# A change to a kernel

A Trainium2 kernel in raw Bass. Each change is traced through the code before it is run; then its result is given, and at the end why.

## The inputs

From the reference program:

~~~python
D_MODEL = 1024
BATCH = 1
SEQ = 512
DEPTH = 2
DEC_BATCH = 8
DEC_SEQ = 4
PAST_LEN = 2048
PAGE_SIZE = 128
N_MIXERS = 2
N_LRU_LAYERS = (DEPTH + 1) // 2
N_SWA_LAYERS = DEPTH // 2
D_RNN = D_MODEL
LRU_BLOCKS = 8
LRU_BLOCK = D_RNN // LRU_BLOCKS
CONV_W = 4
LRU_C = 8.0
N_HEADS = 16
HEAD_DIM = 64
N_KV_HEADS = 2
GROUP = N_HEADS // N_KV_HEADS
WINDOW = 128
BLK = WINDOW
QKV_DIM = (N_HEADS + 2 * N_KV_HEADS) * HEAD_DIM
D_FF = 4 * D_MODEL
ALPHA = (2.0 * DEPTH) ** 0.25
BETA = (8.0 * DEPTH) ** -0.25
LN_EPS = 1e-5
kernel_name = 'hybrid_rglru_swa_sink_decoder_step'
~~~

The reference program's inputs, by name, type and shape:

~~~text
x_prompt: float32 [1, 512, 1024]
x_sample: float32 [8, 4, 1024]
state_lru_h: float32 [1, 8, 1024]
state_lru_conv: float32 [1, 8, 3, 1024]
cache_swa_k: float32 [1, 8, 128, 2, 64]
cache_swa_v: float32 [1, 8, 128, 2, 64]
lru_w_x: float32 [1, 1024, 1024]
lru_b_x: float32 [1, 1024]
lru_w_y: float32 [1, 1024, 1024]
lru_b_y: float32 [1, 1024]
lru_conv_w: float32 [1, 4, 1024]
lru_conv_b: float32 [1, 1024]
lru_w_ga: float32 [1, 8, 128, 128]
lru_b_ga: float32 [1, 8, 128]
lru_w_gi: float32 [1, 8, 128, 128]
lru_b_gi: float32 [1, 8, 128]
lru_lam: float32 [1, 1024]
lru_w_out: float32 [1, 1024, 1024]
lru_b_out: float32 [1, 1024]
swa_w_qkv: float32 [1, 1024, 1280]
swa_b_qkv: float32 [1, 1280]
swa_sinks: float32 [1, 16]
swa_w_o: float32 [1, 1024, 1024]
swa_b_o: float32 [1, 1024]
mlp_w_up: float32 [2, 1024, 4096]
mlp_w_down: float32 [2, 4096, 1024]
ln1_g: float32 [2, 1024]
ln1_b: float32 [2, 1024]
ln2_g: float32 [2, 1024]
ln2_b: float32 [2, 1024]
~~~

## The kernel

This version passes the check below. Parts that the changes do not touch are left out, as marked.

~~~python
import numpy as np
import concourse.bass as bass
from concourse import mybir
from contextlib import ExitStack
F32 = mybir.dt.float32
F32R = mybir.dt.float32r
ALU = mybir.AluOpType
ACT = mybir.ActivationFunctionType
AX = mybir.AxisListType
D = 1024
SEQ, DEC_B, DEC_T = 512, 8, 4
NS = DEC_B * DEC_T
# ... lines 13 to 24 left out
HW = TOK - 256
# ... lines 26 to 38 left out
TILES = (0, 1, 2, 4, 5, 6, 3, 7, 8, 12, 9, 16, 13, 10, 14, 11, 15)
DEC = TILES.index(16)
# ... lines 41 to 46 left out
def build(nc, xp_t, xs_t, vec, w_y, w_x, w_ga, w_gi, w_out, w_qkv, w_o, w_up, w_down,
          ck_t, cache_k, cache_v, y_t, small, k_p, v_p, k_s, v_s):
    ctx = ExitStack()
    with ctx:
# ... lines 51 to 80 left out
        th_r = place("th_r", [128, 2, HW], F32)
# ... lines 82 to 90 left out
        mean = place("mean", [128, HW], F32, t_at["th_r"])
        rstd = place("rstd", [128, HW], F32, t_at["th_r"] + 4 * HW)
# ... lines 93 to 100 left out
        raw_b = place("raw_b", [128, 4, HW], F32, t_at["sq"])
# ... lines 102 to 109 left out
        s2_hi = place("s2_hi", [128, 4, HW], F32R, t_at["gate_hi"])
        s2_lo = place("s2_lo", [128, 4, HW], F32R, t_at["gate_hi"] + 4 * HW * 4)
# ... lines 112 to 140 left out
        s_unit = sem("unit_done")
        s_evA, s_evV = sem("read_by_scalar"), sem("read_by_vector")
# ... lines 143 to 149 left out
        s_scan, s_p = sem("scan_done"), sem("product_ready")
        s_phi, s_plo = sem("product_hi_done"), sem("product_lo_done")
        s_gelu = sem("last_gelu_done")
# ... lines 153 to 167 left out
        s_pv, s_ohi, s_olo = sem("values_done"), sem("mixed_hi"), sem("mixed_lo")
# ... lines 169 to 182 left out
        mark = {}
        special = {}
        def plan(name, who, banks=()):
            mark[name] = len(reader)
# ... lines 187 to 213 left out
        def chunk_unit(l, c, at):
            if c == 0:
                return mark[("first", l)] + at
            if c < CHUNKS - 1:
                return mark[("loop", l)] + 32 * (c - 1) + at
            return mark[("last", l)] + at if at < 13 else mark[("last_rest", l)] + at - 13
# ... lines 220 to 228 left out
        def unit_of(name, L, h, m):
            if name == "down":
                return down_unit(L // 2, CHUNKS - 1, h, m)
            if h == 0:
                return mark[(name, L, 0)] + m
            return mark[(name, L, 1, 0)] + m if m < ahead(L) else mark[(name, L, 1, 1)] + m - ahead(L)
# ... lines 235 to 239 left out
        ab = [(mark[("qkv", 0, 0)] + k) % BANKS for k in range(BANKS)]
# ... lines 241 to 246 left out
        def qkv_unit(g, h, t):
            return mark[("qkv", 1, 1, 2)] + t - 2 if (g, h) == (1, 1) and t >= 2 else mark[("qkv", g, h)] + t
# ... lines 249 to 251 left out
        def read_by(n, who):
            return sum(1 for r in reader[:n] if r == who)
# ... lines 254 to 324 left out
        for p in range(4):
            frees(("pair", p), mark[("y", 2 * p + 1)] + 2)
# ... lines 327 to 337 left out
        def next_jobs(s):
            p, h = s // 2, s % 2
            j = (job_at[("pair", p + 1)] if p < 3 else job_at[("o", 0, 0)])[0]
            return range(j, j + 2) if h == 0 else range(j + 2, j + (5 if p < 3 else 4))
# ... lines 342 to 351 left out
        def mixed_now(o):
            return () if o in (0, 1, DEC) else (o - 1,) if o < 9 else (o - 1, o) if o in (9, DEC + 1) else (o,)
# ... lines 354 to 478 left out
        def _(act):
# ... lines 480 to 485 left out
            def split(js):
                for j in js:
                    hi, _, raw = split_targets(j)
                    kind, w = jobs[j]
                    act.wait_ge(s_arrived[where[j][0]], where[j][1])
                    if kind == "w" and w >= SLOTS:
                        act.wait_ge(s_unit, free_at[w - SLOTS])
                    if kind == "g" and j >= 14:
                        act.wait_ge(s_unit, mark[("gate", 2 * ((j - 4) // 5) - 3)] + 4)
                    A(hi, raw, ACT.Copy).then_inc(s_whi, 1)
# ... lines 496 to 526 left out
            def chain_gates(s):
                p, (_, n) = s // 2, HALF[s % 2]
                m0 = mark[("gate", s)]
                if s >= 1:
                    act.wait_ge(s_p, s)
                for t in range(2):
                    m = 2 * p + t
                    A(th_r[:, t, :n], unit(m0 + 2 * t)[:, :n], ACT.Tanh, bias=dv[:, 0, m:m + 1], scale=0.5)\
                        .then_inc(s_evA, 1)
                    A(th_g[:, t, :n], unit(m0 + 2 * t + 1)[:, :n], ACT.Tanh, bias=dv[:, 1, m:m + 1], scale=0.5)\
                        .then_inc(s_evA, 1)
                act.wait_ge(s_evA, read_by(m0 + 4, "A"))
            def chain_decay(s):
                p, (_, n) = s // 2, HALF[s % 2]
                for t in range(2):
                    m = 2 * p + t
                    last = ordered(A(decay[:, t, :n], th_r[:, t, :n], ACT.Exp, bias=dv[:, 2, m:m + 1],
                                     scale=dv[:, 2, m:m + 1]))
                act.wait_ge(s_seqA, last)
                for t in range(2):
                    m = 2 * p + t
                    last = ordered(A(th_r[:, t, :n], th_r[:, t, :n], ACT.Tanh, bias=dv[:, 3, m:m + 1],
                                     scale=dv[:, 3, m:m + 1]))
                return last
            def chain_root(s, last):
                _, n = HALF[s % 2]
                act.wait_ge(s_seqA, last)
                A(th_r[:, :, :n], th_r[:, :, :n], ACT.Sqrt).then_inc(s_root, 1)
            def chain_hi(s):
                p, (c0, n) = s // 2, HALF[s % 2]
                act.wait_ge(s_p, s + 1)
                A(m_hi[:, 2 * p:2 * p + 2, c0:c0 + n], z[:, s % 2, :, :n], ACT.Copy).then_inc(s_phi, 1)
            def copy_u(s, t):
                p, h = s // 2, s % 2
                n = HALF[h][1]
                src = unit(mark[("x", s)] + t)
# ... lines 563 to 565 left out
                A(u[:, t, 3:3 + 256], src[:, 0:256], ACT.Identity, bias=V("b_x", 2 * p + t)).then_inc(s_evA, 1)
            def gelu(s, t):
                p, (_, n) = s // 2, HALF[s % 2]
                A(z[:, s % 2, t, :n], unit(mark[("y", s)] + t)[:, :n], ACT.Gelu_apprx_tanh,
                  bias=V("b_y", 2 * p + t)).then_inc(s_evA, 1)
            def gelu_in(t):
                A(z[:, 1, t, :], unit(mark[("y", 7)] + t)[:, :HW], ACT.Identity, bias=V("b_y", 6 + t))\
                    .then_inc(s_evA, 1)
            for s in range(8):
# ... lines 575 to 580 left out
                if s:
                    split(next_jobs(s)[:1])
                copy_u(s, 1)
                if s == 0:
                    x_split(1)
                    split([4])
                    split(next_jobs(s)[:1])
# ... lines 588 to 594 left out
                if h == 1 and s < 7:
                    split(next_jobs(s)[1:2])
# ... lines 597 to 602 left out
                if s >= 1:
                    act.wait_ge(s_unit, mark[("gate", s - 1)] + 4)
# ... lines 605 to 613 left out
                split(next_jobs(s)[1 + h:])
            split(next_jobs(7)[1:])
# ... lines 616 to 621 left out
            def square(L, h, m):
                c0, n = HALF[h]
                pos = tile_pos(L, h, m)
                act.wait_ge(s_evV, read_by(unit_of("down" if L % 2 else "o", L, h, m) + 1, "V"))
# ... lines 626 to 631 left out
            act.wait_ge(s_evA, read_by(mark[("y", 7)] + 2, "A"))
            A(z[:, 1, :, :HW], z[:, 1, :, :HW], ACT.Gelu_apprx_tanh).then_inc(s_gelu, 1)
# ... lines 634 to 636 left out
            def norm_stats(L, h):
                _, n = HALF[h]
                m0 = mark[("ln", L, h)]
# ... lines 640 to 642 left out
                A(mean[:, :n], unit(m0)[:, :n], ACT.Copy).then_inc(s_evA, 1)
# ... lines 644 to 676 left out
            def up(l, q, c=0, i=0):
# ... lines 678 to 682 left out
                A(relu[:, q % 2, :n], bank[:, n0 % BANKS, :n], ACT.Relu).then_inc(s_evA, 1)
                act.wait_ge(s_evA, i * 8 + read_by(n0 + 1, "A"))
# ... lines 685 to 688 left out
            def keep(l, c, i, p, t, dst):
                n0 = chunk_unit(l, c, p + t)
                act.wait_ge(s_unit, i * 32 + (n0 + 1))
                A(dst, psum(l, c, p, t)[:, 0:dst.shape[1]], ACT.Copy).then_inc(s_evA, 1)
# ... lines 693 to 696 left out
            def chunk(l, c, i=0):
# ... lines 698 to 702 left out
                if c == 1:
                    token_sum(l, 4, s4_hi[:, :, :], raw_b[:, :, 0:256])
# ... lines 705 to 725 left out
                A(h21[:, :, :], bank[:, b0:b0 + 2, 0:HW], ACT.Relu).then_inc(s_evA, 1)
# ... lines 727 to 742 left out
            def mlp(l):
# ... lines 744 to 756 left out
                token_sum(l, 2, s2_hi[:, :, :], raw_b[:, :, :])
# ... lines 758 to 797 left out
            def qkv(g, h, ts=range(4)):
                c0, n = HALF[h]
                for t in ts:
                    i = 4 * g + t
                    src = unit(qkv_unit(g, h, t))[:, :n]
                    if i < 2:
                        A((k_t if i == 0 else v_t)[:, c0:c0 + n], src, ACT.Identity, bias=V("b_qkv", i))\
                            .then_inc(s_evA, 1)
                    else:
# ... lines 807 to 810 left out
                        A(q_tile(i - 2)[:, c0:c0 + 256], src[:, 0:256], ACT.Identity, bias=bq, scale=HD ** -0.5)\
                            .then_inc(s_evA, 1)
# ... lines 813 to 862 left out
            for o in range(2, 17):
# ... lines 864 to 872 left out
                if o == DEC:
# ... lines 874 to 876 left out
                for v in mixed_now(o):
# ... lines 878 to 891 left out
        def _(dve):
# ... lines 893 to 898 left out
            def split(js):
                for j in js:
                    hi, lo, raw = split_targets(j)
                    dve.wait_ge(s_whi, j + 1)
                    vt.tensor_tensor(lo, raw, hi.bitcast(F32), ALU.subtract).then_inc(s_wlo, 1)
# ... lines 904 to 926 left out
            def token_sums_12(l):
# ... lines 928 to 932 left out
                vt.tensor_copy(raw_b[:, :, 256:HW], raw_a[:, :, 256:HW]).then_inc(s_seqV, 1)
                ordered(vt.tensor_tensor(raw_b[:, :, 0:256], raw_a[:, :, 0:256], hi, ALU.subtract))
                vt.tensor_tensor(raw_b[:, :, 0:256], raw_b[:, :, 0:256], lo, ALU.subtract).then_inc(s_ssum, 1)
# ... lines 936 to 945 left out
            def token_sum_4(l):
                hi, lo = halves(4)
                dve.wait_ge(s_slo, 4 * l + 2)
                ordered(vt.tensor_tensor(raw_b[:, :, 0:256], hi, raw_b[:, :, 0:256], ALU.subtract))
                vt.tensor_tensor(raw_b[:, :, 0:256], raw_b[:, :, 0:256], lo, ALU.add).then_inc(s_ssum, 1)
            def token_lo(l, n, lo, hi, raw):
                dve.wait_ge(s_shi, 4 * l + n)
                vt.tensor_tensor(lo, raw, hi.bitcast(F32), ALU.subtract).then_inc(s_slo, 1)
# ... lines 954 to 971 left out
            def derive_in():
                lam = V("lam", 0, KT)
                ordered(vt.tensor_scalar(tiny[:, 0, :], lam, -1.0, None, ALU.mult))
                vt.tensor_tensor(tiny[:, 1, :], tiny[:, 0, :], lam, ALU.max).then_inc(s_sp, 1)
                vt.tensor_scalar(dv[:, 0, :], V("b_ga", 0, KT), 0.5, None, ALU.mult)
                vt.tensor_scalar(dv[:, 1, :], V("b_gi", 0, KT), 0.5, None, ALU.mult)
                vt.tensor_scalar(dv[:, 4, :], V("b_qkv", 2, KT), HD ** -0.5, None, ALU.mult)
            e, zz, z2, f = (tiny[:, k, :] for k in (2, 3, 4, 5))
            def derive_series():
# ... lines 981 to 983 left out
                ordered(vt.tensor_tensor(zz, e, z2, ALU.mult))
                ordered(vt.tensor_tensor(z2, zz, zz, ALU.mult))
                ordered(vt.tensor_scalar(f, z2, 1.0 / 15.0, None, ALU.mult))
                ordered(vt.scalar_tensor_tensor(f, f, 1.0 / 13, z2, ALU.add, ALU.mult))
            def derive():
                for k in (11, 9, 7, 5, 3):
                    ordered(vt.scalar_tensor_tensor(f, f, 1.0 / k, z2, ALU.add, ALU.mult))
                ordered(vt.scalar_tensor_tensor(f, f, 1.0, zz, ALU.add, ALU.mult))
                ordered(vt.tensor_scalar(f, f, 2.0, None, ALU.mult))
                ordered(vt.tensor_scalar(tiny[:, 0, :], tiny[:, 0, :], 0.0, None, ALU.max))
                ordered(vt.tensor_tensor(f, f, tiny[:, 0, :], ALU.add))
                ordered(vt.tensor_scalar(dv[:, 3, :], f, 2.0, None, ALU.mult))
                vt.tensor_scalar(dv[:, 2, :], f, -4.0, None, ALU.mult).then_inc(s_dv, 1)
            def halo(s):
                p, h = s // 2, s % 2
                if s:
                    dve.wait_ge(s_conv, s)
                if h == 0:
                    vt.memset(u[:, :, 0:3], 0.0).then_inc(s_halo, 1)
                else:
                    at = VEC["conv_state"][0] + 2 * p * DEC_B * 3
                    state = vecs[:, at:at + 2 * DEC_B * 3].rearrange("p (t b k) -> p t b k", t=2, b=DEC_B)
                    for t in range(2):
                        seq[0] += 1
                        vt.tensor_copy(us[:, t, :, 0:3], state[:, t]).then_inc(s_seqV, 1)
                    vt.tensor_copy(u[:, :, 0:3], u[:, :, 256:259]).then_inc(s_halo, 1)
            def gated(s):
                _, n = HALF[s % 2]
                dve.wait_ge(s_evA, read_by(mark[("gate", s)] + 4, "A"))
                vt.scalar_tensor_tensor(th_g[:, :, :n], th_g[:, :, :n], 1.0, xc[s % 2][:, :, :n], ALU.add, ALU.mult)\
                    .then_inc(s_gated, 1)
            def recur(s):
                p, h = s // 2, s % 2
                c0, n = HALF[h]
                dve.wait_ge(s_root, s + 1)
                dve.wait_ge(s_gated, s + 1)
                ordered(vt.scalar_tensor_tensor(th_r[:, :, :n], decay[:, :, :n], 1.0, th_r[:, :, :n],
                                                ALU.add, ALU.mult))
                ordered(vt.scalar_tensor_tensor(th_g[:, :, :n], th_r[:, :, :n], 0.5, th_g[:, :, :n],
                                                ALU.mult, ALU.mult))
                if h == 1:
                    first = slice(256, n, DEC_T)
                    h0 = V("h0", 2 * p * DEC_B, 2 * DEC_B).rearrange("p (t b) -> p t b", t=2)
                    t3 = tiny[:, 6:8, :]
                    ordered(vt.tensor_tensor(t3, decay[:, :, first], h0, ALU.mult))
                    ordered(vt.tensor_tensor(th_g[:, :, first], th_g[:, :, first], t3, ALU.add))
                    ordered(vt.memset(decay[:, :, first], 0.0))
                for t in range(2):
                    m = 2 * p + t
                    init = 0.0 if h == 0 else out_small[:, m, 0:1]
                    ins = vt.tensor_tensor_scan(th_r[:, t, :n], decay[:, t, :n], th_g[:, t, :n], init,
# ... lines 1035 to 1040 stand in the diff
                    vt.tensor_copy(out_small[:, m, 0:1], th_r[:, t, 255:256]).then_inc(s_seqV, 1)
# ... lines 1042 to 1052 stand in the diff
                if s:
                    dve.wait_ge(s_unit, mark[("gate", s - 1)] + 4)
                vt.tensor_tensor(xc_lo[:, :, :n], xc[s % 2][:, :, :n], xc_hi[:, :, :n].bitcast(F32), ALU.subtract)\
                    .then_inc(s_xclo, 1)
            def product_lo(s):
                p, (c0, n) = s // 2, HALF[s % 2]
                dve.wait_ge(s_phi, s + 1)
                vt.tensor_tensor(m_lo[:, 2 * p:2 * p + 2, c0:c0 + n], z[:, s % 2, :, :n],
                                 m_hi[:, 2 * p:2 * p + 2, c0:c0 + n].bitcast(F32), ALU.subtract).then_inc(s_plo, 1)
            halo(0)
            dve.wait_ge(s_vec, 16)
            derive_in()
            derive_series()
            for s in range(8):
                p, h = s // 2, s % 2
                c0, n = HALF[h]
                if s == 0:
                    x_split(1)
                else:
                    split(next_jobs(s)[:1])
                xcs = xc[s % 2]
                dve.wait_ge(s_evA, read_by(mark[("x", s)] + 2, "A"))
                if s >= 2:
                    dve.wait_ge(s_xclo, s - 1)
                for k in range(CONV):
                    for t in range(2):
                        m = 2 * p + t
                        wk = V("conv_w", k * KT + m)
                        xp = xcs[:, t, 0:256]
                        if k == 0:
                            ins = vt.tensor_scalar(xp, u[:, t, 0:256], wk, V("conv_b", m), ALU.mult, ALU.add)
                        else:
                            ins = vt.scalar_tensor_tensor(xp, u[:, t, k:k + 256], wk, xp, ALU.mult, ALU.add)
                        if h == 1:
                            seq[0] += 1
                            ins.then_inc(s_seqV, 1)
                            xs = xcs[:, t, 256:n].rearrange("p (b t) -> p b t", t=DEC_T)
                            if k == 0:
                                ins = vt.tensor_scalar(xs, us[:, t, :, 0:DEC_T], wk, V("conv_b", m), ALU.mult, ALU.add)
                            else:
                                ins = vt.scalar_tensor_tensor(xs, us[:, t, :, k:k + DEC_T], wk, xs, ALU.mult, ALU.add)
                        if k == CONV - 1 and t == 1:
                            ins.then_inc(s_conv, 1)
                        else:
                            seq[0] += 1
                            ins.then_inc(s_seqV, 1)
                    if k < CONV - 1:
                        dve.wait_ge(s_seqV, seq[0])
                if h == 1:
                    for t in range(2):
                        m = 2 * p + t
                        rows = out_small[:, m, 9:36].rearrange("p (b k) -> p b k", k=3)
                        seq[0] += 2
                        vt.tensor_copy(rows[:, 0, :], u[:, t, 256:259]).then_inc(s_seqV, 1)
                        vt.tensor_copy(rows[:, 1:9, :], us[:, t, :, DEC_T:DEC_T + 3]).then_inc(s_seqV, 1)
                if s < 7:
                    halo(s + 1)
                if s >= 2:
                    product_lo(s - 2)
                if s == 0:
                    conv_lo(0)
                    split([4])
                    derive()
                    split(next_jobs(0)[:1])
                    dve.wait_ge(s_vec, 32)
                if s:
                    gated(s - 1)
                    if h == 1 and s < 7:
                        split(next_jobs(s)[1:2])
# ... lines 1122 to 1129 stand in the diff
                    dve.wait_ge(s_evV, n_read - 8)
                vt.tensor_tensor(acc[:, m, c0:c0 + n], src[:, :n], acc[:, m, c0:c0 + n], ALU.add)\
                    .then_inc(s_evV, 1)
                pos = tile_pos(L, h, m)
                if (L, h, m) == (3, 1, KT - 1):
                    return
                dve.wait_ge(s_evV, n_read)
                if pos:
                    dve.wait_ge(s_s1, pos)
                s1 = sums[h][0]
                if m == 0:
                    vt.tensor_copy(s1[:, :n], acc[:, m, c0:c0 + n]).then_inc(s_s1, 1)
                else:
                    vt.tensor_tensor(s1[:, :n], acc[:, m, c0:c0 + n], s1[:, :n], ALU.add).then_inc(s_s1, 1)
            def norm_stats(L, h):
                _, n = HALF[h]
                m0 = mark[("ln", L, h)]
                idx = 2 * L + h
                dve.wait_ge(s_evA, read_by(m0 + 1, "A"))
                ordered(vt.tensor_tensor(msq[:, :n], mean[:, :n], mean[:, :n], ALU.mult))
                vt.tensor_tensor(msq[:, :n], unit(m0 + 1)[:, :n], msq[:, :n], ALU.subtract).then_inc(s_evV, 1)
                dve.wait_ge(s_evV, read_by(m0 + 2, "V"))
                vt.tensor_scalar(msq[:, :n], msq[:, :n], 0.0, EPS, ALU.max, ALU.add).then_inc(s_var, 1)
            def norm_apply(L, h, after_low=lambda t: None, after_mult=lambda t: None, after_centre=lambda: None,
                           after_root=lambda: None):
                c0, n = HALF[h]
                idx = 2 * L + h
                def pair(a, t):
                    return a[:, 2 * t:2 * t + 2, c0:c0 + n]
                def wide(a):
                    return a[:, 0:n].rearrange("p (o n) -> p o n", o=1).broadcast_to([128, 2, n])
                def low(t):
                    if L == 3:
                        return
                    dve.wait_ge(s_y, 8 * idx + 2 * t + 2)
                    vt.tensor_tensor(pair(x_lo, t), pair(acc, t), pair(x_hi, t).bitcast(F32), ALU.subtract)\
                        .then_inc(s_ylo, 2)
                for t in range(4):
                    seq[0] += 1
                    vt.tensor_tensor(pair(acc, t), pair(acc, t), wide(mean), ALU.subtract).then_inc(s_seqV, 1)
                after_centre()
                dve.wait_ge(s_std, idx + 1)
                ordered(vt.reciprocal(rstd[:, :n], rstd[:, :n]))
                after_root()
                for t in range(4):
                    vt.tensor_tensor(pair(acc, t), pair(acc, t), wide(rstd), ALU.mult).then_inc(s_xhat, 1)
                    after_mult(t)
                for t in range(4):
                    low(t)
                    after_low(t)
            def add_tile(name, L, h, m):
                n0 = unit_of(name, L, h, m)
                tile_done(L, h, m, unit(n0), read_by(n0 + 1, "V"))
# ... lines 1183 to 1198 left out
            def up(l, q, c=0, i=0):
# ... lines 1200 to 1202 left out
                dve.wait_ge(s_evA, i * 8 + read_by(n0 + 1, "A"))
                dve.wait_ge(s_hlo, i * 8 + (t0 + 1))
                vt.tensor_tensor(h_sq[:, q % 2, :n], relu[:, q % 2, :n], relu[:, q % 2, :n], ALU.mult)\
# ... lines 1206 to 1210 left out
            def accumulate(l, c, h, m, i=0):
# ... lines 1212 to 1215 left out
                dve.wait_ge(s_evV, i * 19 + (read_by(n0, "V") - 8))
# ... lines 1217 to 1227 left out
            def combine(l, c, i, at, p, kept, kept_at):
                n0 = chunk_unit(l, c, at)
                dve.wait_ge(s_unit, i * 32 + (n0 + 1))
                dve.wait_ge(s_evA, i * 7 + read_by(chunk_unit(l, c, kept_at + 2), "A"))
# ... lines 1232 to 1236 left out
            def relu_sq(l, c, i, kept, at):
                dve.wait_ge(s_evV, i * 19 + read_by(chunk_unit(l, c, at) + 1, "V"))
                vt.scalar_tensor_tensor(kept, kept, 0.0, kept, ALU.max, ALU.mult).then_inc(s_hsq, 2)
# ... lines 1240 to 1244 left out
            def chunk_up(l, c, i=0):
                split_in(l, c, T3, i)
                if c == 1:
                    token_lo(l, 4, s3_lo[:, :, :], s3_hi[:, :, :], raw_a[:, :, :])
# ... lines 1249 to 1267 left out
                    split_in(l, c, D2, i)
                    combine(l, c, i, P3 + 1, P3, h12[:, :, :], P6)
                    relu_sq(l, c, i, h12[:, :, :], P3 + 1)
                split_in(l, c, D3, i)
                hidden_lo(l, c, i, 1, 2, 0)
                dve.wait_ge(s_evA, i * 7 + read_by(chunk_unit(l, c, 16), "A"))
                vt.scalar_tensor_tensor(h21[:, :, :], h21[:, :, :], 0.0, h21[:, :, :], ALU.max, ALU.mult)\
                    .then_inc(s_hsq, 2)
                relu_sq(l, c, i, h22[:, :, :], P7 + 1)
                hidden_lo(l, c, i, 2, 0, 1)
                hidden_lo(l, c, i, 3, 2, 1)
            def chunk_down(l, c, i=0):
                weight_sum(l, c + 1, T1, i)
                weight_sum(l, c + 1, T3, i)
                for m in range(4):
                    accumulate(l, c, 0, m, i)
                split_in(l, c + 1, B11, i)
                weight_sum(l, c + 1, T2, i)
                for m in range(4, 6):
                    accumulate(l, c, 0, m, i)
                split_in(l, c + 1, B21, i)
                weight_sum(l, c + 1, T4, i)
                for m in range(6, 8):
                    accumulate(l, c, 0, m, i)
                split_in(l, c + 1, T2, i)
                split_in(l, c + 1, T1, i)
                for m in range(KT):
                    accumulate(l, c, 1, m, i)
            def mlp(l):
                j0, j7 = slabs_of(l, 0), slabs_of(l, CHUNKS - 1)
                L = 2 * l + 1
                norm_stats(2 * l, 1)
                def rest():
                    for q in range(1, 4):
                        up(l, q)
                        if q > 1:
                            split([j0 + 4 + q])
                def first_sums(t):
                    if t == 3:
                        accumulate_pair(l, 0, 0)
                def sums(t):
                    if t < 3:
                        accumulate_pair(l, 0, 2 * t + 2)
                norm_apply(2 * l, 1, sums, first_sums,
                           after_centre=lambda: (split([j0 + 4, j0 + 5]), up(l, 0), rest()))
                token_sums_12(l)
                token_lo(l, 1, s1_lo[:, :, :], s1_hi[:, :, :], raw_a[:, :, :])
                token_sum_3(l, 0)
# ... lines 1316 to 1324 stand in the diff
                weight_sum(l, 1, T1)
                weight_sum(l, 1, T3)
                weight_sum(l, 1, T2)
                accumulate_pair(l, 1, 4)
                accumulate(l, 0, 1, 6)
                accumulate(l, 0, 1, 7)
                split_in(l, 1, B21)
                split_in(l, 1, T2)
                split_in(l, 1, T1)
                token_sum_4(l)
                weight_sum(l, 1, T4)
                token_lo(l, 3, s4_lo[:, :, :], s4_hi[:, :, :], raw_b[:, :, 0:256])
                chunk_up(l, 1)
                chunk_down(l, 1)
                with dve.Fori(0, CHUNKS - 4) as i:
                    chunk_up(l, 2, i)
                    chunk_down(l, 2, i)
                chunk_up(l, CHUNKS - 2)
                for m in range(KT):
                    accumulate(l, CHUNKS - 2, 0, m)
                    if m >= 4:
                        split([j7 + m - 4])
                for m in range(KT):
                    accumulate(l, CHUNKS - 2, 1, m)
                for q in range(4):
                    for k in ((0, 1), (2,), (3,), ())[q]:
                        split([j7 + 4 + k])
                    up(l, q, CHUNKS - 1)
                for m in range(KT):
                    add_tile("down", L, 0, m)
                up(l, 4, CHUNKS - 1)
                norm_stats(L, 0)
                gj = job_at[("qkv", 0)][0]
                def ups(t):
                    if t == 0:
                        up(l, 6, CHUNKS - 1)
                def tail(t):
                    if t == 0:
                        up(l, 7, CHUNKS - 1)
                        if l == 0:
                            split([gj])
                    if t == 1 or t == 2:
                        add_tile("down", L, 1, 2 * t - 2)
                        add_tile("down", L, 1, 2 * t - 1)
                norm_apply(L, 0, tail, ups,
                           after_centre=lambda: up(l, 5, CHUNKS - 1))
                for m in range(4, KT):
                    add_tile("down", L, 1, m)
# ... lines 1373 to 1389 left out
            norm_apply(1, 1, after_centre=lambda: split([qj + 1, qj + 2]), after_root=lambda: split([qj + 3]))
            def mask_max(o):
                T = TILES[o]
                w = step_width(T)
                st = stat[:, o % 4]
                if o >= PROBS:
                    dve.wait_ge(s_pt, o - PROBS + 1)
                sink = V("sinks", 4 * (T % 4), 4) if T < 16 else V("sink_rows", 0, 4)
                seq[0] += 1
                vt.tensor_copy(probs[:, o % PROBS, :, w:w + 1], sink.rearrange("p (e c) -> p e c", c=1))\
                    .then_inc(s_seqV, 1)
                dve.wait_ge(s_sc, o + 1)
                pr = probs[:, o % PROBS, :, 0:w]
                src = bank[:, SCORE[0]:SCORE[0] + 2, :].rearrange("p v (i c) -> p (v i) c", i=2)[:, :, 0:w]
                if T < 16:
                    mk = V("mask", 2 * WIN - w, w).rearrange("p (o c) -> p o c", o=1).broadcast_to([128, 4, w])
                    vt.tensor_tensor(pr, src, mk, ALU.add).then_inc(s_sm, 1)
                else:
                    mk = V("mask_rows", 0, 2 * w).rearrange("p (b c) -> p b c", b=2)
                    for v in range(2):
                        ins = vt.tensor_tensor(pr[:, 2 * v:2 * v + 2, :], src[:, 2 * v:2 * v + 2, :], mk, ALU.add)
                        if v == 0:
                            seq[0] += 1
                            ins.then_inc(s_seqV, 1)
                    ins.then_inc(s_sm, 1)
                dve.wait_ge(s_sm, o + 1)
                dve.wait_ge(s_seqV, seq[0])
                vt.tensor_reduce(st[:, 1, :], probs[:, o % PROBS, :, 0:w + 1], AX.X, ALU.max, negate=True)\
                    .then_inc(s_max, 1)
            def denominators(o):
                st = stat[:, o % 4]
                dve.wait_ge(s_exp, 4 * o + 4)
                vt.reciprocal(st[:, 6, :], st[:, 2, :]).then_inc(s_den, 1)
            def mixed_lo(o):
                dve.wait_ge(s_ohi, o + 1)
                dst, src = mixed(o, x_lo)
                hi, _ = mixed(o, x_hi)
                vt.tensor_tensor(dst, src, hi.bitcast(F32), ALU.subtract).then_inc(s_olo, 1)
            mask_max(0)
            mask_max(1)
            denominators(0)
            split(range(qj + 4, qj + 6))
            mask_max(2)
            denominators(1)
            mask_max(3)
            denominators(2)
            mask_max(4)
            denominators(3)
            mixed_lo(0)
# ... lines 1439 to 1451 stand in the diff
            def columns(t):
                return acc[:, 2 * t:2 * t + 2, 256:TOK]
            def spread(b):
                return bank[:, b, 0:HW].rearrange("p (o n) -> p o n", o=1).broadcast_to([128, 2, HW])
            def centre(t):
                dve.wait_ge(s_sqt, tile_pos(3, 1, 2 * t + 1) + 1)
                seq[0] += 1
                vt.tensor_tensor(columns(t), columns(t), spread(mean_bank), ALU.subtract).then_inc(s_seqV, 1)
            dve.wait_ge(s_fin, 1)
            centre(0)
            centre(1)
            dve.wait_ge(s_fin, 3)
            dve.wait_ge(s_finsq, 1)
            ordered(vt.tensor_tensor(fin[:, 4:7], bank[0:96, square_bank, 0:3], fin[:, 0:3], ALU.subtract))
            vt.tensor_scalar(fin[:, 4:7], fin[:, 4:7], 0.0, EPS, ALU.max, ALU.add).then_inc(s_finvar, 1)
            centre(2)
            dve.wait_ge(s_finstd, 1)
            ordered(vt.reciprocal(fin[:, 8:11], fin[:, 4:7]))
            vt.tensor_tensor(diag[:, :, :], V("ident", 0, 96)[0:96, :].rearrange("p (o n) -> p o n", o=1)
                             .broadcast_to([96, 3, 96]),
                             fin[:, 8:11].rearrange("p (b o) -> p b o", o=1).broadcast_to([96, 3, 96]), ALU.mult)\
                .then_inc(s_diag, 1)
            centre(3)
            dve.wait_ge(s_seqV, seq[0])
            dve.wait_ge(s_finroot, 1)
            for t in range(4):
                vt.scalar_tensor_tensor(columns(t), columns(t), float(D), spread(root_bank), ALU.mult, ALU.mult)\
                    .then_inc(s_xhat, 1)
            for k in (5, 7):
                dve.wait_ge(s_xhat, 4 * 7 + k // 2 + 1)
                a = acc[:, k, 256:TOK]
                vt.tensor_scalar(a, a, V("ln_g", 3 * KT + k), V("ln_b", 3 * KT + k), ALU.mult, ALU.add)\
                  .then_inc(s_yfin, 1)
        @block.gpsimd
        def _(pool):
            pt = nc.gpsimd
            seq = [0]
            pool.wait_ge(s_vec, 16)
            def residual0(h, ks=range(KT)):
                c0, n = HALF[h]
                for k in ks:
                    pool.wait_ge(s_xlo, 4 * h + k // 2 + 1)
                    pt.tensor_scalar(acc[:, k, c0:c0 + n], acc[:, k, c0:c0 + n], ALPHA, V("b_out", k),
                                     ALU.mult, ALU.add).then_inc(s_res0, 1)
            residual0(0, range(6))
            def low_product(s):
                p, (c0, n) = s // 2, HALF[s % 2]
                pool.wait_ge(s_phi, s + 1)
# ... lines 1500 to 1518 left out
            def residual(L, h):
                c0, n = HALF[h]
                idx = 2 * L + h
                for k in range(KT):
                    a = acc[:, k, c0:c0 + n]
                    if L == 1:
                        pool.wait_ge(s_ylo, 8 * 3 + (k + 1 if h else 2))
                        pt.tensor_scalar(a, a, ALPHA, V("b_o", k), ALU.mult, ALU.add).then_inc(s_res, 1)
                    elif k % 2:
                        pool.wait_ge(s_xhat, 4 * idx + k // 2 + 1)
                        pt.tensor_scalar(a, a, V("ln_g", L * KT + k), V("ln_b", L * KT + k), ALU.mult, ALU.add)\
# ... lines 1530 to 1535 left out
            def mlp(l):
# ... lines 1537 to 1543 left out
                if l:
                    for k in (1, 3):
                        pool.wait_ge(s_xhat, 4 * 7 + k // 2 + 1)
                        a = acc[:, k, 256:TOK]
                        pt.tensor_scalar(a, a, V("ln_g", 3 * KT + k), V("ln_b", 3 * KT + k), ALU.mult, ALU.add)\
# ... lines 1549 to 1560 left out
            def normalise(o):
                w = step_width(TILES[o])
                pool.wait_ge(s_den, o + 1)
                for e in range(4):
                    pr = probs[:, o % PROBS, e, 0:w]
                    pt.tensor_scalar(pr, pr, stat[:, o % 4, 6, e:e + 1], 1.0, ALU.mult, ALU.mult).then_inc(s_nrm, 1)
# ... lines 1567 to 1589 left out
        def _(pe):
            mm = nc.tensor.matmul
            def free_bank(n):
                if n >= BANKS:
                    prev = used_before(n)
                    who = reader[prev]
                    pe.wait_ge(s_evA if who == "A" else s_evV, read_by(prev + 1, who))
# ... lines 1597 to 1620 left out
            def gates(s):
# ... lines 1622 to 1625 left out
                for t in range(2):
                    for g in range(2):
                        n0 = mark[("gate", s)] + 2 * t + g
# ... lines 1629 to 1632 left out
            def norm_sums(L, h):
                _, n = HALF[h]
                n0 = mark[("ln", L, h)]
                pe.wait_ge(s_s1, tile_pos(L, h, 7) + 1)
                free_bank(n0)
                mm(bank[:, n0 % BANKS, :n], ones[:, :], sums[h][0][:, :n], start=True, stop=True).then_inc(s_unit, 1)
                pe.wait_ge(s_s2, tile_pos(L, h, 7) + 1)
                free_bank(n0 + 1)
                mm(bank[:, (n0 + 1) % BANKS, :n], ones[:, :], sums[h][1][:, :n], start=True, stop=True)\
                    .then_inc(s_unit, 1)
# ... lines 1643 to 1687 left out
            for s in range(8):
# ... lines 1689 to 1696 left out
                else:
# ... lines 1698 to 1700 left out
                    for t in range(2):
                        pair_unit(mark[("x", s)] + t, w0, t, h)
# ... lines 1703 to 1705 left out
                for t in range(2):
                    pair_unit(mark[("y", s)] + t, w0 + 2, t, h)
# ... lines 1708 to 1748 left out
            def project(l):
                L = 2 * l
                src = (m_hi, m_lo) if l == 0 else (x_hi, x_lo)
                for h in range(l, 2):
                    for m in range(KT):
                        j, w0 = job_at[("o", l, m // 4)]
                        if l == 0 and h == 0:
# ... lines 1756 to 1761 left out
                            continue
                        if (h, m) == (1, ahead(L)):
                            norm_sums(L, 0)
                        if l == 0 and m < 2 and h == 1:
                            if m == 0:
                                two_tiles(unit_of("o", L, 1, 0), lambda t: quad_pieces(w0, t, 1, *src))
                            continue
# ... lines 1769 to 1817 left out
            def chunk_up(l, c, w0, i=0):
# ... lines 1819 to 1822 left out
                s2 = (s2_hi[:, :, :], s2_lo[:, :, :])
                s3 = (s3_hi[:, :, :], s3_lo[:, :, :])
                s4 = (s4_hi[:, :, :], s4_lo[:, :, :])
                def added(b):
                    return s_evV, i * 19 + read_by(base - 8 + b + 1, "V")
                def kept(p, t):
                    return s_evA, i * 7 + read_by(base + p + t + 1, "A")
                def weights(k_w):
                    pe.wait_ge(s_wlo, i * SPLITS + (split_no(l, c, k_w) + 1))
                weights(B11)
                for t in range(2):
                    winograd(l, c, P1, t, w0, i, B11, 256, a11, True, added(6 + t))
                weights(B21)
                for t in range(2):
                    winograd(l, c, P2, t, w0, i, B21, 256, a12, True, added(2 + t))
                weights(T2)
                pe.wait_ge(s_slo, 4 * l + 2)
                for t in range(2):
                    winograd(l, c, P6, t, w0, i, T2, HW, s2, False, kept(P1, t))
                weights(T1)
                for t in range(2):
                    winograd(l, c, P5, t, w0, i, T1, HW, s1, True, added(4 + t))
                weights(T3)
                pe.wait_ge(s_slo, 4 * l + 4)
                for t in range(2):
                    winograd(l, c, P7, t, w0, i, T3, HW, s3, False, kept(P6, t))
                weights(B22)
                for t in range(2):
                    winograd(l, c, P3, t, w0, i, B22, 256, s4, False, kept(P5, t))
                weights(T4)
                for t in range(2):
                    winograd(l, c, P4, t, w0, i, T4, HW, a22, False,
                             (s_evV, i * 19 + read_by(base + P7 + 2, "V")))
            def down_bank(l, c, h, m, i):
                if h == 0 and 0 < c < CHUNKS - 1:
                    if m < 6:
                        reads = (0, P2 + 2, P3 + 2)[m // 2]
                        pe.wait_ge(s_evV, i * 19 + read_by(chunk_unit(l, c, reads), "V"))
                    else:
                        pe.wait_ge(s_evA, i * 7 + read_by(chunk_unit(l, c, 16), "A"))
                else:
                    loop_bank(down_unit(l, c, h, m), i)
            def loop_bank(n, i):
                prev = n - BANKS
                if reader[prev] == "A":
                    pe.wait_ge(s_evA, i * 7 + read_by(prev + 1, "A"))
                else:
                    pe.wait_ge(s_evV, i * 19 + read_by(prev + 1, "V"))
            def mlp(l):
                j0, w0 = job_at[("mlp", l)]
                idx = 4 * l
# ... lines 1874 to 1880 stand in the diff
                down(l, 0, 1, w0)
                chunk_up(l, 1, w0)
                down(l, 1, 0, w0)
                down(l, 1, 1, w0)
                with pe.Fori(0, CHUNKS - 4) as i:
                    chunk_up(l, 2, w0, i)
                    down(l, 2, 0, w0, i)
                    down(l, 2, 1, w0, i)
                chunk_up(l, last - 1, w0)
                down(l, last - 1, 0, w0)
                down(l, last - 1, 1, w0)
                up(l, last, 0, w0)
                down(l, last, 0, w0)
                up(l, last, 1, w0, ts=(0,))
                norm_sums(2 * l + 1, 0)
                up(l, last, 1, w0, ts=(1, 2, 3))
                down(l, last, 1, w0)
            def scores(o):
                T, b0 = TILES[o], SCORE[0]
                if o:
                    pe.wait_ge(s_sm, o)
                    pe.wait_ge(s_evA, read_by(qk_units(T) + 1, "A"))
                else:
                    pe.wait_ge(s_evA, read_by(qkv_unit(1, 0, 1) + 1, "A"))
                if T < 16:
                    n = T // 4
                    lo = 0 if n == 0 else WIN * (n - 1)
                    w = step_width(T)
                    for v in range(2):
                        for e in range(2):
                            ins = mm(bank[:, b0 + v, 256 * e:256 * e + w],
                                     q_tile(2 * (T % 4) + e)[HD * v:HD * v + HD, WIN * n:WIN * n + WIN],
                                     k_t[HD * v:HD * v + HD, lo:lo + w], start=True, stop=True)
                else:
                    pe.wait_ge(s_cache, 32)
                    for v in range(2):
                        for bq in range(2):
                            for j in range(4):
                                b = 4 * bq + j
                                out = bank[32 * j:32 * j + 32, b0 + v, 256 * bq:256 * bq + WIN + NS]
                                qs = q_s[HD * v:HD * v + HD, b, :, :]
                                mm(out[:, 0:WIN], qs, kc_t[HD * v:HD * v + HD, b, :], start=True, stop=True)
                                ins = mm(out[:, WIN:WIN + NS], qs, k_t[HD * v:HD * v + HD, SEQ:TOK],
                                         start=True, stop=True)
                ins.then_inc(s_sc, 1)
            def transposes(o):
                w = step_width(TILES[o])
                pe.wait_ge(s_nrm, 4 * o + 4)
# ... lines 1929 to 1936 left out
            def values(o):
# ... lines 1938 to 1943 left out
                if o == 1:
                    pe.wait_ge(s_evA, read_by(qkv_unit(2, 0, 1) + 1, "A"))
# ... lines 1946 to 1954 left out
            def decode_rows():
                o = DEC
# ... lines 1957 to 1968 left out
            def decode_columns():
                pe.wait_ge(s_rowsc, 1)
                for v in range(2):
                    for bq in range(2):
                        ins = mm(bank[HD * v:HD * v + HD, PV[DEC % 2], 128 * bq:128 * bq + 128],
# ... lines 1974 to 1991 left out
            qkv_group(0, 0, lambda: norm_sums(1, 1))
# ... lines 1993 to 1998 left out
            pe.wait_ge(s_evA, read_by(qkv_unit(1, 0, 3) + 1, "A"))
# ... lines 2000 to 2004 left out
            pe.wait_ge(s_evA, read_by(qkv_unit(2, 0, 0) + 1, "A"))
# ... lines 2006 to 2013 left out
            for o in range(2, 17):
# ... lines 2015 to 2017 left out
                if o == DEC + 1:
# ... lines 2019 to 2026 left out
                if o == DEC:
                    decode_rows()
                for v in mixed_now(o):
                    if v != DEC:
# ... lines 2031 to 2036 left out
            pe.wait_ge(s_evV, read_by(unit_of("down", 3, 1, 7) + 1, "V"))
# ... lines 2038 to 2125 left out
~~~

## The check

Each version is built for the chip and then run in the instruction-level simulator with its race detector on. The run must end, and the outputs must be finite and agree with the reference within bounds. A version can fail by a data race, a semaphore race, a deadlock, NaN or inf, wrong values, a read of memory that it has not written, or a refusal by the build. The simulator fills memory that was never written with NaN and refuses most reads of bytes that still belong to an earlier tile.

## Change 1, to the kernel above

~~~diff
--- before.py
+++ after.py
@@ -1035,6 +1035,11 @@
                                                 ALU.mult, ALU.add)
                     ins.then_inc(s_scan, 1)
                 dve.wait_ge(s_scan, 2 * s + 2)
+                if s < 7:
+                    dve.wait_ge(s_evA, read_by(mark[("y", s)] + 2, "A"))
+                else:
+                    dve.wait_ge(s_gelu, 1)
+                vt.tensor_tensor(z[:, s % 2, :, :n], th_r[:, :, :n], z[:, s % 2, :, :n], ALU.mult).then_inc(s_p, 1)
                 for t in range(2):
                     m = 2 * p + t
                     seq[0] += 1
@@ -1042,11 +1047,6 @@
                     if h == 1:
                         seq[0] += 1
                         vt.tensor_copy(out_small[:, m, 1:9], th_r[:, t, 256 + DEC_T - 1:n:DEC_T]).then_inc(s_seqV, 1)
-                if s < 7:
-                    dve.wait_ge(s_evA, read_by(mark[("y", s)] + 2, "A"))
-                else:
-                    dve.wait_ge(s_gelu, 1)
-                vt.tensor_tensor(z[:, s % 2, :, :n], th_r[:, :, :n], z[:, s % 2, :, :n], ALU.mult).then_inc(s_p, 1)
             def conv_lo(s):
                 n = HALF[s % 2][1]
                 dve.wait_ge(s_xchi, s + 1)
@@ -1122,8 +1122,10 @@
                     conv_lo(s)
                     recur(s - 1)
                     if s == 7:
+                        split(next_jobs(7)[1:])
                         product_lo(6)
-                split(next_jobs(s)[1 + h if s < 7 else 1:])
+                if s < 7:
+                    split(next_jobs(s)[1 + h:])
             def tile_done(L, h, m, src, n_read):
                 c0, n = HALF[h]
                 if n_read > 8:
@@ -1316,9 +1318,9 @@
                 up(l, 4)
                 token_sum_3(l, 1)
                 up(l, 5)
-                token_lo(l, 2, s2_lo[:, :, :], s2_hi[:, :, :], raw_b[:, :, :])
                 up(l, 6)
                 up(l, 7)
+                token_lo(l, 2, s2_lo[:, :, :], s2_hi[:, :, :], raw_b[:, :, :])
                 split_in(l, 1, B11)
                 accumulate_pair(l, 1, 0)
                 accumulate_pair(l, 1, 2)
@@ -1439,13 +1441,19 @@
             for o in range(2, 17):
                 if o + 3 < 17:
                     mask_max(o + 3)
+                if o == DEC - 3:
+                    denominators(o + 1)
+                    for v in mixed_now(o - 1):
+                        mixed_lo(v)
                 if late_now(o) is not None:
                     dve.wait_ge(s_res, 16)
                     add_tile("o", 2, 0, late_now(o))
+                if o == DEC - 4:
+                    continue
+                if o + 2 < 17:
+                    denominators(o + 2)
                 for v in mixed_now(o):
                     mixed_lo(v)
-                if o + 2 < 17:
-                    denominators(o + 2)
             dve.wait_ge(s_wlo, job_at[("o", 1, 0)][0] + 8)
             tiles("o", 2, (), next_slabs(("mlp", 1)))
             mlp(1)
@@ -1874,7 +1882,7 @@
                 last = CHUNKS - 1
                 group_by_half(up_unit(l, 0, 0, 0), 0, lambda t: quad_pieces(w0, t, 0),
                               lambda k: ((s_wlo, j0 + k // 2 + 1), (s_ylo, 8 * idx + k + 1)),
-                              lambda: norm_sums(2 * l, 1), 1)
+                              lambda: norm_sums(2 * l, 1), 2 - l)
                 down(l, 0, 0, w0)
                 group_by_half(up_unit(l, 0, 1, 0), 1, lambda t: quad_pieces(w0, t, 1),
                               lambda k: ((s_ylo, 8 * (idx + 1) + k + 1),))
~~~

### Trace

1. The hunks, in order.
- `recur`: the product into `z` (wait on `s_evA` or `s_gelu`, increment of `s_p`) moves ahead of the `out_small` copies that read `th_r`.
- Loop s = 7: `split(next_jobs(7)[1:])` moves ahead of `product_lo(6)`.
- `mlp`: `token_lo(l, 2, ...)` (`s2_lo`, `s_slo`) moves after `up(l, 6)` and `up(l, 7)`.
- Attention loop on Vector: `denominators` and `mixed_lo` are reordered, with special trips at `DEC - 4` and `DEC - 3`.
- TensorE `group_by_half`: the last argument changes from 1 to `2 - l`.

2. The `recur` operands. The product reads `th_r` after `dve.wait_ge(s_scan, 2 * s + 2)`, so both scans are complete. Its read of `z` keeps its own wait. Reader and writer are both legal on Vector. The new position gives the product correct inputs.

3. Is `out_small[:, m, 0:1]` still ready as the next half's `init`? The copies increment `s_seqV` and are counted in `seq[0]`. The following convolution contains `dve.wait_ge(s_seqV, seq[0])`, and for recur(7) the `ordered` calls precede the scans. The initial state remains ordered.

4. Who overwrites `th_r` next? On Scalar, `chain_gates(s)` does `act.wait_ge(s_p, s)`, then `A(th_r[:, t, :n], ..., ACT.Tanh, ...)`. With s = 1 this waits for the product of recur(0). The two copies `vt.tensor_copy(out_small[:, m, 0:1], th_r[:, t, 255:256])` formerly preceded that product in the strict Vector FIFO, so its completion stood for theirs. After the change they follow it, and `s_p = 1` says nothing of them. Column 255 is inside `:n`.

5. Does another wait cover the copies? In the loop, conv(s) follows recur(s-2) on Vector and waits on `s_seqV`. If Scalar waits for `s_conv` s+1 before `chain_gates(s-1)`, those copies are covered. The calls of `chain_gates` are left out, so the middle trips stay open.

6. The final trip has less cover. Recur(6) runs on Vector in loop s = 7, after conv(7) and `conv_lo(7)`. It now issues scans, product (`s_p` becomes 7), then copies from `th_r[:, 0, 255]` and `th_r[:, 1, 255]`. `chain_gates(7)` needs gate units 7, whose activation inputs come from conv(7), `xc_hi` and `conv_lo(7)`, all earlier than recur(6). There is no conv(8). Its printed wait is `s_p >= 7`, satisfied by the product alone. Scalar may therefore write `th_r` while Vector still has the copies to run. `s_seqV` is not waited on in the printed `chain_gates`. The Trainium skill's overview states that engines run in parallel and synchronise only through semaphores. This is an unordered read and write.

7. Could another printed wait close it indirectly? Scalar's splits wait for arrivals and `s_unit`. `chain_hi(6)` waits for the same `s_p` 7. Vector's later splits and `product_lo(6)` do follow the copies, but no printed wait of `chain_gates` takes their increments. The call site at 616 to 621 is left out. On the printed lines the hazard stands.

8. The split before `product_lo(6)`: it waits for `s_whi`, fed by Scalar's `split(next_jobs(7)[1:])`. That split depends on arrivals and freed slots, not on `s_plo` in its printed body. `m_lo` is only delayed. No cycle is visible.

9. `token_lo(l, 2)`: it reads `raw_b` and `s2_hi`, neither written by the printed lines of `up`. TensorE first needs this result in `chunk_up` at `s_slo, 4 * l + 2`, after the first-chunk ups. The `s_slo` order 1, 2, 4, 3 is kept.

10. Attention: `TILES.index(16)` is 11, so the special trips are 7 and 8. Before the loop, denominators 0 to 3 run; trips 2 to 6 issue 4 to 8. Trip 7 issues `mask_max(10)`, then continues, skipping 9 and `mixed_lo(6)`. Trip 8 issues `mask_max(11)`, denominator 9, `mixed_lo(6)`, then denominator 10 and `mixed_lo(7)`. Trip 9 issues 11, and trip 14 issues 16. Each runs once, in order, so `s_den` and `s_olo` counts hold. Denominator 9 uses stat slot 1 and `mask_max(11)` slot 3. A cycle would need scores(11) behind transposes(9) on TensorE, which the omitted loop decides.

11. `2 - l` is 2 for l = 0 and 1 for l = 1. `norm_sums` still has its `s_s1`, `s_s2` and `free_bank` waits. The body of `group_by_half` is left out; no fault is shown.

12. The strongest finding is the `th_r` write in `chain_gates(7)` against the moved copies of recur(6), with only `s_p` between them. It lies in the first layer, before the attention and MLP changes. The expected first failure is the race detector reporting this overlap.

Verdict before the run: it fails with a data race (chance of passing: 18 in 100).

### Result

The version failed with a data race.

~~~text
RaceCondition: Single-core race (core 0)
WRITE(th_r_68) without proper synchronization with prior op READ(th_r_68) which is DVE instruction #84, but this WRITE is only synchronized with DVE instructions through #83.
Prior Instruction I-2501 : DVE TensorCopy out=[dt.float32@out_small_65_set:[[288, 128], [1, 1]]] in=[dt.float32@th_r_68_set+255:[[576, 128], [1, 1]]]  update:S[vector_order]++1
Current Instruction I-676 : ACT Activation wait:S[unit_done]>=15 out=[dt.float32@th_r_68_set:[[576, 128], [1, 288]]] in=[dt.float32@bank_set+3072:[[4096, 128], [1, 288]], dt.float32@dv_63_set:[[96, 128], [1, 1]], 0.5, 0] func=ActivationFunctionType.Tanh  update:S[read_by_scalar]++1
~~~

## Trying a fix

Step 4 found it: DVE #84 copies `th_r` column 255 in `recur(0)`, after product #83 raises `s_p`. The 288-column Tanh in `chain_gates(1)`, also waiting for unit 15, overwrites it. A repair must let `s_p` cover both copies and signal the product separately.

~~~diff
--- before.py
+++ after.py
@@ -151,4 +151,5 @@
         s_phi, s_plo = sem("product_hi_done"), sem("product_lo_done")
         s_gelu = sem("last_gelu_done")
+        s_made = sem("product_made")
         s_sqt, s_s1, s_s2 = sem("square_ready"), sem("sum_added"), sem("square_added")
         s_var, s_std = sem("variance_ready"), sem("deviation_ready")
@@ -555,5 +556,5 @@
             def chain_hi(s):
                 p, (c0, n) = s // 2, HALF[s % 2]
-                act.wait_ge(s_p, s + 1)
+                act.wait_ge(s_made, s + 1)
                 A(m_hi[:, 2 * p:2 * p + 2, c0:c0 + n], z[:, s % 2, :, :n], ACT.Copy).then_inc(s_phi, 1)
             def copy_u(s, t):
@@ -1029,4 +1030,5 @@
                     ordered(vt.tensor_tensor(th_g[:, :, first], th_g[:, :, first], t3, ALU.add))
                     ordered(vt.memset(decay[:, :, first], 0.0))
+                    dve.wait_ge(s_p, s)
                 for t in range(2):
                     m = 2 * p + t
@@ -1040,12 +1042,17 @@
                 else:
                     dve.wait_ge(s_gelu, 1)
-                vt.tensor_tensor(z[:, s % 2, :, :n], th_r[:, :, :n], z[:, s % 2, :, :n], ALU.mult).then_inc(s_p, 1)
+                vt.tensor_tensor(z[:, s % 2, :, :n], th_r[:, :, :n], z[:, s % 2, :, :n], ALU.mult).then_inc(s_made, 1)
                 for t in range(2):
                     m = 2 * p + t
-                    seq[0] += 1
-                    vt.tensor_copy(out_small[:, m, 0:1], th_r[:, t, 255:256]).then_inc(s_seqV, 1)
+                    ins = vt.tensor_copy(out_small[:, m, 0:1], th_r[:, t, 255:256])
                     if h == 1:
                         seq[0] += 1
-                        vt.tensor_copy(out_small[:, m, 1:9], th_r[:, t, 256 + DEC_T - 1:n:DEC_T]).then_inc(s_seqV, 1)
+                        ins.then_inc(s_seqV, 1)
+                        ins = vt.tensor_copy(out_small[:, m, 1:9], th_r[:, t, 256 + DEC_T - 1:n:DEC_T])
+                    if t == 1:
+                        ins.then_inc(s_p, 1)
+                    else:
+                        seq[0] += 1
+                        ins.then_inc(s_seqV, 1)
             def conv_lo(s):
                 n = HALF[s % 2][1]
~~~

The last copy raises `s_p`, so `chain_gates` waits for the copies in every half, while `chain_hi` can start on `s_made` after the product. That copy leaves the `s_seqV` count together with its `seq[0]` step, and the wait for `s_p` before odd scans protects `init`. The risks are a left-out fixed count of `s_seqV`, the semaphore total, and a fault in the attention order or `2 - l` that this race hid. A pass is more likely than not. Chance of passing: 70 in 100.

The patched version passed the check.

The run confirms that the patch cures the race: `s_p` again follows the copies, and `s_made` keeps the product early for `chain_hi`. It gives up an early `s_p` for `chain_gates` and adds a semaphore. "A repair must" is too strong, since another semaphore could order the copies; "in every half" omits that `chain_gates(0)` takes no such wait. Not run on a chip, and no hunk was tested alone.

## Why change 1 failed

The rule comes from the code and the message: a semaphore covers only work up to the instruction that increments it. The older order relied on the Vector queue, a strict FIFO by the Trainium skill's PSUM page. A chip is exposed as well: the skill's overview calls unsynchronised access to the same memory a real hazard, and a wrong value in `out_small` would be the `init` of the next half's scan.

The trace in hindsight. The verdict was right. Step 4 decided it, and already named the reported pair: "With s = 1 this waits for the product of recur(0)".

Step 5 left the middle trips open on a supposition about `s_conv`, and did not follow up step 4's first trip, where the report fell. Steps 6 and 12 then chose a later instance: "the `th_r` write in `chain_gates(7)` against the moved copies of recur(6)". That pair has the same form, but no message names it.

Step 9's "`s_slo` order 1, 2, 4, 3" is wrong as counts: the `token_lo` calls carry 1, 2, 3, 4, and only the buffers run s1, s2, s4, s3.

The patched version keeps the edits of steps 8 to 11 and passes, so none of them fails this check, though none was tested alone. Steps 5, 7 and 9 to 11 rested partly on left-out lines.

To carry over. When an instruction carrying a cross-engine increment is moved ahead of same-queue readers of a buffer, check whether the engine that next overwrites the buffer waits, directly or through other waits, for an increment by those readers or by a later compute instruction or drain of their queue, starting with the first trip.
